# A change to a kernel

A Trainium2 kernel in Tile. Each change is traced through the code before it is run; then its result is given, and at the end why.

## The inputs

From the reference program:

~~~python
D_MODEL = 1024
BATCH = 1
SEQ = 1024
DEPTH = 2
N_META = 16
BLOCK = 128
PAD = BLOCK - N_META
MLA_HEADS = 8
MLA_NOPE = 64
MLA_ROPE = 32
MLA_QK = MLA_NOPE + MLA_ROPE
MLA_V = 64
Q_LORA = 384
KV_LORA = 256
ROPE_BASE = 10000.0
FOX_HEADS = 8
FOX_DIM = 64
CONV_WIDTH = 3
D_FF = 4 * D_MODEL
EPS = 1e-6
NEG = -1e30
N_EVEN = (DEPTH + 1) // 2
N_ODD = DEPTH // 2
ATTN_SPLITS = (Q_LORA, KV_LORA, MLA_ROPE, FOX_HEADS * FOX_DIM, FOX_HEADS * FOX_DIM, FOX_HEADS * FOX_DIM, FOX_HEADS)
ATTN_IN = Q_LORA + KV_LORA + MLA_ROPE + 3 * FOX_HEADS * FOX_DIM + FOX_HEADS
MIX_OUT = MLA_HEADS * MLA_V + FOX_HEADS * FOX_DIM
kernel_name = "hybrid_mla_fox_shortconv_trunk"
_drawn_inputs = setup_inputs
def setup_inputs(seed: int = 0) -> dict:
    key = jax.random.key(seed)
    ks = iter(jax.random.split(key, 32))
    def nrm(shape, scale):
        return jax.random.normal(next(ks), shape, jnp.float32) * scale
    def gain(shape):
        return 1.0 + 0.02 * jax.random.normal(next(ks), shape, jnp.float32)
    out_scale = (2.0 * DEPTH) ** -0.5
    return {
        "x": nrm((BATCH, SEQ, D_MODEL), 1.0),
        "meta_tokens": nrm((N_META, D_MODEL), 1.0),
        "g_mix": gain((DEPTH, D_MODEL)),
        "g_mlp": gain((DEPTH, D_MODEL)),
        "w_in_attn": nrm((N_EVEN, D_MODEL, ATTN_IN), D_MODEL ** -0.5),
        "g_cq": gain((N_EVEN, Q_LORA)),
        "w_uq": nrm((N_EVEN, Q_LORA, MLA_HEADS * MLA_QK), Q_LORA ** -0.5),
        "g_ckv": gain((N_EVEN, KV_LORA)),
        "w_ukv": nrm((N_EVEN, KV_LORA, MLA_HEADS * (MLA_NOPE + MLA_V)), KV_LORA ** -0.5),
        "g_q_mla": gain((N_EVEN, MLA_QK)),
        "g_k_mla": gain((N_EVEN, MLA_QK)),
        "g_q_fox": gain((N_EVEN, FOX_DIM)),
        "g_k_fox": gain((N_EVEN, FOX_DIM)),
        "b_forget": 2.0 + nrm((N_EVEN, FOX_HEADS), 0.1),
        "w_out_attn": nrm((N_EVEN, MIX_OUT, D_MODEL), MIX_OUT ** -0.5 * out_scale),
        "w_in_conv": nrm((N_ODD, D_MODEL, 3 * D_MODEL), D_MODEL ** -0.5),
        "conv_w": nrm((N_ODD, CONV_WIDTH, D_MODEL), CONV_WIDTH ** -0.5),
        "w_out_conv": nrm((N_ODD, D_MODEL, D_MODEL), D_MODEL ** -0.5 * out_scale),
        "w_mlp_up": nrm((DEPTH, D_MODEL, D_FF), D_MODEL ** -0.5),
        "w_mlp_down": nrm((DEPTH, D_FF, D_MODEL), D_FF ** -0.5 * out_scale),
    }
def setup_inputs(seed=0):
    import zlib
    import numpy as np
    out = dict(_drawn_inputs(seed))
    spreads = {}
    factors = {'g_mix': 3.743,
     'g_mlp': 3.4,
     'g_cq': 8.0,
     'g_ckv': 8.0,
     'g_q_mla': 8.0,
     'g_k_mla': 8.0,
     'g_q_fox': 8.0,
     'g_k_fox': 8.0,
     'b_forget': 64.0}
    for name, (base, spread) in spreads.items():
        noise = np.random.default_rng([zlib.crc32(name.encode()), seed]).standard_normal(out[name].shape)
        drawn = base * np.exp(spread * noise) if base else spread * noise
        out[name] = __import__('jax').numpy.asarray(drawn.astype(out[name].dtype))
    for name, factor in factors.items():
        out[name] = (out[name] * factor).astype(out[name].dtype)
    return out
~~~

## The kernel

This version passes the check below. Parts that the changes do not touch are left out, as marked.

~~~python
from contextlib import ExitStack
import numpy as np
import concourse.bass as bass
import concourse.tile as tile
from concourse import mybir
from concourse.masks import make_identity
from concourse._compat import with_exitstack
F32 = mybir.dt.float32
BF16 = mybir.dt.bfloat16
F32R = mybir.dt.float32r
AF = mybir.ActivationFunctionType
ALU = mybir.AluOpType
AX = mybir.AxisListType
PSUM = bass.MemoryType.PSUM
DRAM = bass.MemoryType.DRAM
P = 128
D = 1024
KD = 8
NM = 16
NT = 1040
C0 = 14
NC = NT - C0
NTT = 9
EPS = 1e-6
NEG = -1e30
BIG = 3.0e38
NQL, NKL = 384, 256
DFF = 4096
LAG = 3
ORDER = [(1, 2, 3, 4, 5, 6, 7, 8)] * 16
NS = 6
NPT = 10
FR = 28 / 56
LR = 1.3
PRE = 0
BT = 3
EV = lambda j, n: n % 3 == 0
TT = [(P * i, P) for i in range(8)] + [(1024, 16)]
def _split(n, most):
    parts = -(-n // most)
    w = -(-n // parts)
    w += w % 2
    return [(a, min(n, a + w)) for a in range(0, n, w)]
@with_exitstack
def trunk(ctx: ExitStack, tc: tile.TileContext, a: dict, out: bass.AP):
    nc = tc.nc
    V, S, G, T = nc.vector, nc.scalar, nc.gpsimd, nc.tensor
    def mm(ps, l, r, first, last):
        T.matmul(ps, lhsT=l, rhs=r, start=first, stop=last)
    def f(t):
        return t.bitcast(F32)
    def f32r(t):
        return t.bitcast(F32R)
    const = ctx.enter_context(tc.tile_pool(name="const", bufs=1))
    small = ctx.enter_context(tc.tile_pool(name="small", bufs=3))
    S.preload_act_table_set("natural_log_exp_and_others")
    ident = const.tile([P, P], F32, name="ident")
    make_identity(nc, ident)
    ones = const.tile([P, P], F32, name="ones")
    G.memset(ones, 1.0)
    gain = const.tile([P, 4, KD], F32, name="gain")
    nc.sync.dma_start(out=gain, in_=a["gain"])
    def rsqrt(out, var, n, scale, shape, tag, pool=small, w=None):
        e = V
        v = pool.tile(shape, F32, name="rs" + tag + "v")[:n]
        v = v if w is None else v[:, :w]
        e.tensor_scalar(out=v, in0=var, scalar1=scale, scalar2=EPS, op0=ALU.mult, op1=ALU.add)
        y = pool.tile(shape, F32, name="rs" + tag + "y")[:n]
        y = y if w is None else y[:, :w]
        S.activation(out=y, in_=v, func=AF.Ln)
        S.activation(out=y, in_=y, func=AF.Exp, scale=-0.5)
        t = pool.tile(shape, F32, name="rs" + tag + "t")[:n]
        t = t if w is None else t[:, :w]
        e.tensor_tensor(out=t, in0=y, in1=y, op=ALU.mult)
        e.tensor_tensor(out=t, in0=t, in1=v, op=ALU.mult)
        e.tensor_scalar(out=t, in0=t, scalar1=-0.5, scalar2=1.5, op0=ALU.mult, op1=ALU.add)
        e.tensor_tensor(out=out, in0=y, in1=t, op=ALU.mult)
    outs = ExitStack()
    with ExitStack() as att:
        ac = att.enter_context(tc.tile_pool(name="ac", bufs=1, side="right"))
        r = ac.tile([P, NTT], F32, name="r")
        kpe = ac.tile([P, NTT, 32], F32, name="kpe")
        sspe = ac.tile([P, NTT], F32, name="sspe")
        lat = ac.tile([P, 2, NTT], F32, name="lat")
        G.memset(lat, 1.0)
        lf = ac.tile([P, NTT, 8], F32, name="lf")
        G.memset(lf, 0.0)
        G.memset(kpe, 0.0)
        F0 = ac.tile([16, 8], F32, name="F0")
        Fq = ac.tile([P, 8, 8], F32, name="Fq")
        dr = ctx.enter_context(tc.tile_pool(name="dr", bufs=1, space=DRAM))
        frow_d = dr.tile([8, NT], F32, name="frow_d")
        c_d = dr.tile([NT, NQL + NKL], F32, name="c_d")
        mix_d = [dr.tile([P, NC], F32, name=f"mix_d{p}") for p in range(8)]
        fop_d = [dr.tile([8, P, NT], F32, name=f"fop_d{w}") for w in range(2)]
        qk_d = [dr.tile([8, P, NTT, 96], F32, name=f"qk_d{w}") for w in range(2)]
        v_d = [dr.tile([4, P, NTT, P], F32, name=f"v_d{w}") for w in range(2)]
        h_d = [dr.tile([P, NC], F32, name=f"h_d{m}") for m in range(KD)]
        op = att.enter_context(tc.tile_pool(name="op", bufs=8, side="right", reuse_waits="tile"))
        psum = att.enter_context(tc.tile_pool(name="psA", bufs=1, space=PSUM))
        banks = {"sc": 3, "tr": 3, "pq": 1, "av": 1}
        def bank(tag):
            return psum.tile([P, 512], F32, name=tag, bufs=banks[tag])
        with ExitStack() as s1:
            hg = s1.enter_context(tc.tile_pool(name="hg", bufs=1, side="right"))
            wst = s1.enter_context(tc.tile_pool(name="wst", bufs=4, side="right"))
            wsp = s1.enter_context(tc.tile_pool(name="wsp", bufs=11, side="right"))
            jk = s1.enter_context(tc.tile_pool(name="jk", bufs=2, side="right"))
            def weight(name, N, k):
                raw = wst.tile([P, 512], F32, name="wraw")[:, :N]
                nc.sync.dma_start(out=raw, in_=a[name][:, k, :])
                h = wsp.tile([P, 512], F32R, name="wH")[:, :N]
                l = wsp.tile([P, 512], F32R, name="wL")[:, :N]
                V.tensor_copy(out=h, in_=raw)
                G.tensor_tensor(out=l, in0=raw, in1=f(h), op=ALU.subtract)
                return h, l
            def weights(name, N):
                w = [weight(name, N, k) for k in range(KD)]
                return [x[0] for x in w], [x[1] for x in w]
            xs = ExitStack()
            xp = xs.enter_context(tc.tile_pool(name="xp", bufs=1))
            acc = [xp.tile([P, 9 * P], F32, name=f"acc{n}") for n in range(2)]
            for t, e in zip(acc, (G, V)):
                e.memset(t, 0.0)
            H, L, W0 = [], [], []
            part = [bank(t)[:, :296] for t in ("sc", "sc", "sc", "tr", "tr", "tr", "pq")]
            for k in range(KD):
                xk = xp.tile([P, NT], F32, name="xk", bufs=3)
                h = hg.tile([P, NT], F32R, name=f"hgH{k}")
                l = hg.tile([P, NT], F32R, name=f"hgL{k}")
                g = gain[:, 0, k:k + 1]
                cuts = (0, 256, 512, NT) if k == 0 else (0, NT)
                for n in range(len(cuts) - 1):
                    c = slice(cuts[n], cuts[n + 1])
                    nc.sync.dma_start(out=xk[:, c], in_=a["xT"][k][:, c])
                    if n == 0:
                        W0.append(weight("w_g0", 296, k))
                    S.activation(out=h[:, c], in_=xk[:, c], func=AF.Copy, scale=g)
                    V.scalar_tensor_tensor(out=l[:, c], in0=xk[:, c], scalar=g, in1=f(h)[:, c], op0=ALU.mult, op1=ALU.subtract)
                sq = xp.tile([P, NT], F32, name="xsq", bufs=2)
                S.activation(out=sq, in_=xk, func=AF.Square)
                (G, V)[k % 2].tensor_tensor(out=acc[k % 2][:, :NT], in0=acc[k % 2][:, :NT], in1=sq, op=ALU.add)
                H.append(h)
                L.append(l)
                for i in range(7):
                    for n, (x, w) in enumerate(((h, W0[k][0]), (h, W0[k][1]), (l, W0[k][0]))):
                        mm(part[i], x[:, P * i:P * i + P], w, k == 0 and n == 0, k == KD - 1 and n == 2)
            cs = ac.tile([P, NTT, 32], F32, name="cs")
            nc.scalar.dma_start(out=cs, in_=a["cossin"])
            grope = ac.tile([P, 2, 32], F32, name="grope")
            nc.scalar.dma_start(out=grope, in_=a["g_rope"].partition_broadcast(P))
            bfor = ac.tile([P, 8], F32, name="bfor")
            nc.scalar.dma_start(out=bfor, in_=a["b_forget"].partition_broadcast(P))
            gfox = ac.tile([P, 2, 64], F32, name="gfox")
            nc.scalar.dma_start(out=gfox, in_=a["g_fox"].partition_broadcast(P))
            gmla = ac.tile([P, 2], F32, name="gmla")
            V.memset(gmla, 1.0)
            nc.scalar.dma_start(out=gmla[0:64, :], in_=a["g_nope"])
            gc = ac.tile([P, 5], F32, name="gc")
# ... lines 160 to 162 left out
            for w in range(2):
                tb = ac.tile([P, NTT, 4, 16], F32, name=f"tab{w}")
                g1 = grope[:, w, 0:16].unsqueeze(1).broadcast_to([P, NTT, 16])
                g2 = grope[:, w, 16:32].unsqueeze(1).broadcast_to([P, NTT, 16])
                for n, (x0, g) in enumerate(((0, g1), (0, g2), (16, g2), (16, g1))):
                    V.tensor_tensor(out=tb[:, :, n, :], in0=cs[:, :, x0:x0 + 16], in1=g, op=ALU.mult)
                tab.append(tb)
            zmask = ac.tile([P, NT], BF16, name="zmask")
            G.memset(zmask, 0.0)
            G.affine_select(out=zmask[:, 912:], in_=zmask[:, 912:], compare_op=ALU.is_ge, fill=NEG, base=0,
                            pattern=[[-1, P]], channel_multiplier=1)
            identb = ac.tile([P, P], BF16, name="identb")
            V.tensor_copy(out=identb, in_=ident)
            maskb = zmask[:, 912:]
            tri = ac.tile([P, P], F32, name="tri")
            G.memset(tri, 1.0)
            G.affine_select(out=tri, in_=tri, compare_op=ALU.is_ge, fill=0.0, base=0, pattern=[[1, P]], channel_multiplier=-1)
            pss = bank("av")
            V.tensor_tensor(out=acc[0], in0=acc[0], in1=acc[1], op=ALU.add)
            for i in range(NTT):
# ... lines 183 to 185 left out
            r2 = small.tile([P, NTT], F32, name="r2", bufs=1)
            V.tensor_tensor(out=r2, in0=r, in1=r, op=ALU.mult)
            def project(i, WH, WL, N):
                t0, m = TT[i]
                ps = bank("sc")[:m, :N]
                n = 0
                for k in range(KD):
                    for x, w in ((H, WH), (H, WL), (L, WH)):
                        mm(ps, x[k][:, t0:t0 + m], w[k], n == 0, n == 23)
                        n += 1
                return ps
            def latent(ps, i, m, n, c0, which):
                j = jk.tile([P, 512], F32, name="jk")[:m, :n]
                S.activation(out=j, in_=ps, func=AF.Square, accum_out=lat[:m, which, i:i + 1])
                j = jk.tile([P, 512], F32, name="cr")[:m, :n]
                V.tensor_copy(out=j, in_=ps)
                nc.sync.dma_start(out=c_d[TT[i][0]:TT[i][0] + m, c0:c0 + n], in_=j)
            W = [x[0] for x in W0], [x[1] for x in W0]
            for i, (t0, m) in enumerate(TT):
                ps = part[i] if i < 7 else project(i, *W, 296)
                latent(ps[:, 0:NKL], i, m, NKL, NQL, 1)
                V.tensor_copy(out=kpe[:m, i, :], in_=ps[:, 256:288])
                V.tensor_copy(out=lf[:m, i, :], in_=ps[:, 288:296])
            V.tensor_tensor(out=kpe, in0=kpe, in1=r.unsqueeze(2).broadcast_to([P, NTT, 32]), op=ALU.mult)
            V.tensor_tensor(out=lf, in0=lf, in1=r.unsqueeze(2).broadcast_to([P, NTT, 8]), op=ALU.mult)
            V.tensor_tensor(out=lf, in0=lf, in1=bfor.unsqueeze(1).broadcast_to([P, NTT, 8]), op=ALU.add)
            fx = ExitStack()
            fp = fx.enter_context(tc.tile_pool(name="fp", bufs=1, reuse_waits="tile"))
            sh = [P, NTT, 8]
            az = fp.tile(sh, F32, name="az", bufs=1)
# ... lines 216 to 219 left out
            den = fp.tile(sh, F32, name="den", bufs=1)
# ... lines 221 to 223 left out
            s2 = fp.tile(sh, F32, name="s2", bufs=1)
# ... lines 225 to 231 left out
            j = fp.tile([P, NTT, 32], F32, name="pesq", bufs=1)
            V.tensor_tensor(out=j, in0=kpe, in1=kpe, op=ALU.mult)
            V.tensor_reduce(out=sspe, in_=j, axis=AX.X, op=ALU.add)
            kro = fp.tile([P, NTT, 32], F32, name="kro", bufs=1)
            V.tensor_tensor(out=kro, in0=kpe, in1=tab[1][:, :, 0:2, :].rearrange("p t a b -> p t (a b)"), op=ALU.mult)
            for w in range(2):
                V.tensor_tensor(out=j[:, :, 16 * w:16 * w + 16], in0=kpe[:, :, 16 - 16 * w:32 - 16 * w],
                                in1=tab[1][:, :, 2 + w, :], op=ALU.mult)
            V.tensor_tensor(out=kpe[:, :, 0:16], in0=kro[:, :, 0:16], in1=j[:, :, 0:16], op=ALU.subtract)
            V.tensor_tensor(out=kpe[:, :, 16:32], in0=kro[:, :, 16:32], in1=j[:, :, 16:32], op=ALU.add)
            W = weights("w_g1", NQL)
            for i, (t0, m) in enumerate(TT):
                ps = project(i, *W, NQL)
                latent(ps, i, m, NQL, 0, 0)
            for w, n in ((0, NQL), (1, NKL)):
                V.tensor_tensor(out=lat[:, w], in0=lat[:, w], in1=r2, op=ALU.mult)
                rsqrt(lat[:, w], lat[:, w], P, 1.0 / n, [P, NTT], "r")
                V.tensor_tensor(out=lat[:, w], in0=lat[:, w], in1=r, op=ALU.mult)
            frow = fp.tile([8, NT], F32, name="frow", bufs=1)
            pre = fp.tile([P, NTT, 8], F32, name="pre", bufs=1)
            G.memset(pre[:, 0, :], 0.0)
            for i in range(1, NTT):
                G.tensor_tensor(out=pre[:, i, :], in0=pre[:, i - 1, :], in1=lf[:, i - 1, :], op=ALU.add)
            pq = bank("av")
            for i0, i1 in ((0, 4), (4, 8), (8, 9)):
                ps = bank("tr")
                n = 0
                for i in range(i0, i1):
                    m = TT[i][1]
                    mm(ps[0:8, n:n + m], lf[:, i, :], tri[:, :m], True, False)
                    mm(ps[0:8, n:n + m], pre[:, i, :], ones[:, :m], False, True)
                    n += m
                V.tensor_copy(out=frow[:, P * i0:P * i0 + n], in_=ps[0:8, 0:n])
            T.transpose(pq[0:16, 64:72], frow[:, 0:16], ident[0:8, 0:8])
            for j_ in range(8):
                T.transpose(pq[:, 8 * j_:8 * j_ + 8], frow[:, 16 + P * j_:16 + P * j_ + P], ident[0:8, 0:8])
            V.tensor_copy(out=Fq.rearrange("p a b -> p (a b)"), in_=pq[:, 0:64])
            V.tensor_copy(out=F0, in_=pq[0:16, 64:72])
            V.tensor_scalar(out=frow, in0=frow, scalar1=-1.0, scalar2=None, op0=ALU.mult)
            nc.sync.dma_start(out=frow_d, in_=frow)
            fx.close()
            fs = s1.enter_context(tc.tile_pool(name="fs", bufs=2, reuse_waits="tile"))
            late = []
            def turn(w, t0, m, hl):
                ts = fs.tile([P, 8, P], F32, name="ts")
                for h0 in (0, 4):
                    pt = bank("tr")
                    for h in range(4):
                        T.transpose(pt[:, P * h:P * h + m], f(hl)[:, h0 + h, :], ident[:m, :m])
                    o = f32r(ts)[:, h0:h0 + 4, :m]
                    x = pt.rearrange("p (h t) -> p h t", t=P)[:, :, :m]
                    if h0:
                        V.tensor_copy(out=o, in_=x)
                    else:
                        S.copy(out=o, in_=x)
                nc.sync.dma_start(out=fop_d[w].rearrange("h p t -> p h t")[:, :, t0:t0 + m], in_=ts[:, :, :m])
            for w in range(2):
                W = weights(f"w_g{2 + w}", 512)
                for i, (t0, m) in enumerate(TT):
                    ps = project(i, *W, 512)
                    j = jk.tile([P, 512], F32, name="jk")[:m]
                    S.activation(out=j, in_=ps, func=AF.Square)
                    ss = small.tile([P, 8], F32, name="fss")[:m]
                    V.tensor_reduce(out=ss, in_=j.rearrange("p (h d) -> p h d", d=64), axis=AX.X, op=ALU.add)
                    V.tensor_scalar(out=ss, in0=ss, scalar1=r2[:m, i:i + 1], scalar2=None, op0=ALU.mult)
                    rr = small.tile([P, 8], F32, name="frr")[:m]
                    rsqrt(rr, ss, m, 1.0 / 64, [P, 8], "f")
                    V.tensor_scalar(out=rr, in0=rr, scalar1=r[:m, i:i + 1], scalar2=None, op0=ALU.mult)
                    x = jk.tile([P, 512], F32, name="cr")[:m].rearrange("p (h d) -> p h d", d=64)
                    V.tensor_tensor(out=x, in0=ps.rearrange("p (h d) -> p h d", d=64),
                                    in1=rr.unsqueeze(2).broadcast_to([m, 8, 64]), op=ALU.mult)
                    G.tensor_tensor(out=x, in0=x, in1=gfox[:m, w].unsqueeze(1).broadcast_to([m, 8, 64]), op=ALU.mult)
                    hl = fs.tile([P, 8, P], F32R, name="hl", bufs=3)[:m]
                    S.copy(out=hl[:, :, 0:64], in_=x)
                    G.tensor_tensor(out=hl[:, :, 64:128], in0=x, in1=f(hl)[:, :, 0:64], op=ALU.subtract)
                    late.append((w, t0, m, hl))
                    if len(late) > 2:
                        turn(*late.pop(0))
            W = weights("w_g4", 512)
            for i, (t0, m) in enumerate(TT):
                ps = project(i, *W, 512)
                if late:
                    turn(*late.pop(0))
                x = jk.tile([P, 512], F32, name="cr")[:m]
                S.activation(out=x, in_=ps, func=AF.Copy, scale=r[:m, i:i + 1])
                nc.scalar.dma_start(out=v_d[0].rearrange("r p i d -> p r i d")[:m, :, i], in_=x.rearrange("p (r d) -> p r d", d=P))
        tm = att.enter_context(tc.tile_pool(name="tm", bufs=2, side="right", reuse_waits="tile"))
        awork = att.enter_context(tc.tile_pool(name="awork", bufs=1, side="right", reuse_waits="tile"))
        Sb = [awork.tile([P, 9 * P], F32, name=f"Sb{n}") for n in range(NS)]
        wet = [0] * NS
        scount = [0]
        S0 = awork.tile([16, 16, 16], F32, name="S0")
        bias0 = awork.tile([16, 8, 16], F32, name="bias0")
        MS = 96.0 ** -0.5
        hq, vt = {}, {}
        def operand():
            return op.tile([P, NT], F32, name="op")
        def tokens(t, src):
            nc.sync.dma_start(out=t[:, 0:8], in_=src[:, 0:8])
            nc.sync.dma_start(out=t[0:16, 8], in_=src[0:16, 8])
        def values_load(h):
            if h % 2 == 0:
                vt[h // 2] = tm.tile([P, NTT, P], F32, name="v")
                tokens(vt[h // 2], v_d[1 - h // 8][h % 8 // 2])
        def first_scores(h, bias0, scale):
            ps = bank("sc")
            pp = hq[h][0]
            for x, (Q, K) in enumerate(pp):
                mm(ps[:, :256], Q[:, 0:P], K[:, 0:256], x == 0, x == len(pp) - 1)
            V.scalar_tensor_tensor(out=S0[:, h, :], in0=ps[0:16, 0:16], scalar=scale, in1=bias0, op0=ALU.mult, op1=ALU.add)
        def fox_prep(h):
            Q, K1, K2, nf = [operand() for _ in range(4)]
            w = h % 8
            nc.sync.dma_start(out=Q, in_=fop_d[0][w])
            nc.sync.dma_start(out=K1, in_=fop_d[1][w])
            nc.sync.dma_start(out=K2[0:64], in_=fop_d[1][w, 64:128])
            nc.sync.dma_start(out=K2[64:128], in_=fop_d[1][w, 0:64])
            nc.sync.dma_start(out=nf, in_=frow_d[w].partition_broadcast(P))
            Q, K1, K2 = f32r(Q), f32r(K1), f32r(K2)
            hq[h] = [(Q, K1), (Q, K2)], nf
# ... lines 352 to 357 left out
        def mla_prep(h):
# ... lines 359 to 361 left out
            for w in range(2):
                x.append(tm.tile([P, NTT, 96], F32, name=f"tm{w}"))
                tokens(x[w], qk_d[w][h])
            yield
            for w in range(2):
                h_, l_ = [f32r(operand()) for _ in range(2)]
                for i0, i1 in ((0, 4), (4, 8), (8, 9)):
                    ps = bank("tr")
                    for i in range(i0, i1):
                        m = TT[i][1]
                        T.transpose(ps[:96, P * (i - i0):P * (i - i0) + m], x[w][:m, i], ident[:m, :m])
                    n = sum(TT[i][1] for i in range(i0, i1))
                    c = slice(P * i0, P * i0 + n)
                    S.activation(out=h_[:96, c], in_=ps[:96, :n], func=AF.Copy, scale=gmla[:96, w:w + 1])
                    V.scalar_tensor_tensor(out=l_[:96, c], in0=ps[:96, :n], scalar=gmla[:96, w:w + 1], in1=f(h_)[:96, c],
                                           op0=ALU.mult, op1=ALU.subtract)
                    yield
                ops += [h_[:96], l_[:96]]
# ... lines 380 to 382 left out
        def softmax(h, j):
# ... lines 384 to 393 left out
            mx = small.tile([P, 4], F32, name="mx", bufs=6)
            n = 0
            for c0, c1 in _split(nk, 512):
                ps = bank("sc")
                w = max(c1 - c0, 256)
                dg = fox and c1 > q0
# ... lines 400 to 410 left out
            if fox:
                t = Fq[:, j - 1, h - 8:h - 7]
                nm = small.tile([P, 1], F32, name="nm", bufs=6)
                V.tensor_scalar(out=nm, in0=mx[:, n - 1:n], scalar1=t, scalar2=t, op0=ALU.subtract, op1=ALU.add)
            ls = small.tile([P, 1], F32, name="ls", bufs=6)
            S.activation(out=sb[:, :nk], in_=sb[:, :nk], func=AF.Exp, bias=nm, scale=-1.0, accum_out=ls)
# ... lines 417 to 420 left out
        def transposes(h, j, sb):
# ... lines 422 to 424 left out
            if j == base + 1:
                pts[h] = [[awork.tile([P, BT, 256], F32, name="pt", bufs=NPT) for _ in range(-(-(hv[1] + 1) // BT))]
                          for hv in halves]
            pt, jj = pts[h][x], halves[x].index(j)
            for b0 in range(0, j + 1, BT):
                b1 = min(j + 1, b0 + BT)
                ps = bank("tr")
                for b in range(b0, b1):
                    T.transpose(ps[:, P * (b - b0):P * (b - b0) + P], sb[:, P * b:P * b + P], ident)
                o = pt[b0 // BT][:, :b1 - b0, P * jj:P * jj + P]
                i = ps[:, :P * (b1 - b0)].rearrange("p (b q) -> p b q", q=P)
                if EV(j, b0 // BT):
                    V.tensor_copy(out=o, in_=i)
                else:
                    S.copy(out=o, in_=i)
            if j == base + 4:
                values(h, halves, pts.pop(h))
        def values(h, halves, pt):
            av = bank("av")
            v = vt[h // 2]
            plans = [[(i, P, 0, 256) for i in range(ja)] + [(i, P, 128, 256) for i in range(ja, jb)]
# ... lines 446 to 452 left out
            o = awork.tile([P, 256], F32, name="mixo", bufs=3)
            S.copy(out=o, in_=av[:, 0:256])
            dst = mix_d[h // 2][64 * (h % 2):64 * (h % 2) + 64]
            c = 2 + P * (halves[0][0] - 1)
# ... lines 457 to 459 left out
        def first_attend(h0):
            s0 = S0[:, h0:h0 + 8, :]
            v0 = awork.tile([16, 4, P], F32, name="v0")
            nc.sync.dma_start(out=v0, in_=v_d[1 - h0 // 8].rearrange("r p i d -> p r i d")[0:16, :, 0])
            mx0 = small.tile([16, 8], F32, name="mx0", bufs=1)
            V.tensor_reduce(out=mx0, in_=s0, axis=AX.X, op=ALU.max)
            V.tensor_tensor(out=s0, in0=s0, in1=mx0.unsqueeze(2).broadcast_to([16, 8, 16]), op=ALU.subtract)
            S.activation(out=s0, in_=s0, func=AF.Exp)
            V.tensor_reduce(out=mx0, in_=s0, axis=AX.X, op=ALU.add)
            V.reciprocal(out=mx0, in_=mx0)
            V.tensor_tensor(out=s0, in0=s0, in1=mx0.unsqueeze(2).broadcast_to([16, 8, 16]), op=ALU.mult)
            ps = bank("tr")
            for h in range(8):
                T.transpose(ps[0:16, 16 * h:16 * h + 16], s0[:, h, :], ident[:16, :16])
            pt0 = awork.tile([16, 8, 16], F32, name="pt0")
            V.tensor_copy(out=pt0.rearrange("p a b -> p (a b)"), in_=ps[0:16, 0:128])
            av = bank("av")
            for h in range(8):
                x = h % 2
                mm(av[64 * x:64 * x + 64, 2 * (h // 2):2 * (h // 2) + 2], v0[:, h // 2, 64 * x:64 * x + 64],
                   pt0[:, h, 14:16], True, True)
            o = awork.tile([P, 8], F32, name="mix0", bufs=1)
# ... lines 482 to 484 left out
        lat2 = ac.tile([P, 2, NTT], F32, name="lat2")
        spe = ac.tile([P, 2, NTT], F32, name="spe")
        V.tensor_tensor(out=lat2, in0=lat, in1=lat, op=ALU.mult)
        V.tensor_scalar(out=lat2, in0=lat2, scalar1=1.0 / 96, scalar2=None, op0=ALU.mult)
        V.memset(spe, EPS)
        V.tensor_scalar(out=spe[:, 1], in0=sspe, scalar1=1.0 / 96, scalar2=EPS, op0=ALU.mult, op1=ALU.add)
        def latent_heads():
            with ExitStack() as st:
                mw = st.enter_context(tc.tile_pool(name="mw", bufs=2, reuse_waits="tile"))
                for which, (k0, K, d) in enumerate(((0, 3, 96), (3, 2, 64))):
                    n4 = (4 * 96, 512)[which]
                    WH = mw.tile([P, 2304], F32R, name="mwH", bufs=1)[:, :2 * K * n4].rearrange("p (k n) -> p k n", k=K)
                    WL = mw.tile([P, 2304], F32R, name="mwL", bufs=1)[:, :2 * K * n4].rearrange("p (k n) -> p k n", k=K)
                    for k in range(K):
                        raw = mw.tile([P, 1024], F32, name="mraw")[:, :2 * n4]
                        nc.sync.dma_start(out=raw, in_=a[("w_uq", "w_ukv")[which]][k])
                        g = gc[:, k0 + k:k0 + k + 1]
                        S.activation(out=WH[:, k], in_=raw, func=AF.Copy, scale=g)
                        V.scalar_tensor_tensor(out=WL[:, k], in0=raw, scalar=g, in1=f(WH)[:, k], op0=ALU.mult, op1=ALU.subtract)
                        yield
                    cs_ = [None] * (NTT + 1)
                    def turn(i):
                        t0, m = TT[i]
                        cn = mw.tile([P, NQL], F32, name="cn")[:m, :P * K]
                        nc.sync.dma_start(out=cn, in_=c_d[t0:t0 + m, P * k0:P * (k0 + K)])
                        ps = bank("tr")
                        for k in range(K):
                            T.transpose(ps[:, P * k:P * k + m], cn[:, P * k:P * k + P], ident[:m, :m])
                        cH = mw.tile([P, 3, P], F32R, name="cH")[:, :K, :m]
                        cL = mw.tile([P, 3, P], F32R, name="cL")[:, :K, :m]
                        x = ps.rearrange("p (k t) -> p k t", t=P)[:, :K, :m]
                        S.copy(out=cH, in_=x)
                        V.tensor_tensor(out=cL, in0=x, in1=f(cH), op=ALU.subtract)
                        cs_[i] = cH, cL
                    turn(0)
                    for i, (t0, m) in enumerate(TT):
                        if i + 1 < NTT:
                            turn(i + 1)
                            yield
                        cH, cL = cs_[i]
                        qk = mw.tile([P, 8, 96], F32, name="qk")[:m]
                        ss = small.tile([P, 8], F32, name="mss")[:m]
                        if which:
                            vv = mw.tile([P, 512], F32, name="vv")[:m]
                        for quad in range(2):
                            ps = bank("pq")[:m, :n4]
                            n = 0
                            for k in range(K):
                                for x, w in ((cH, WH), (cH, WL), (cL, WH)):
                                    mm(ps, x[:, k], w[:, k, quad * n4:quad * n4 + n4], n == 0, n == 3 * K - 1)
                                    n += 1
                            hs = slice(4 * quad, 4 * quad + 4)
                            x = ps[:, :4 * d].rearrange("p (h d) -> p h d", d=d)
                            j = mw.tile([P, NQL], F32, name="mjk")[:m, :4 * d].rearrange("p (h d) -> p h d", d=d)
                            S.activation(out=j, in_=x, func=AF.Square)
                            S.copy(out=qk[:, hs, :d], in_=x)
                            if which:
                                S.activation(out=vv[:, 256 * quad:256 * quad + 256], in_=ps[:, 256:512], func=AF.Copy,
                                             scale=lat[:m, 1, i:i + 1])
                            V.tensor_reduce(out=ss[:, hs], in_=j, axis=AX.X, op=ALU.add)
                            yield
                        V.tensor_scalar(out=ss, in0=ss, scalar1=lat2[:m, which, i:i + 1], scalar2=spe[:m, which, i:i + 1],
                                        op0=ALU.mult, op1=ALU.add)
                        y, t, rr = [small.tile([P, 8], F32, name="m" + n)[:m] for n in "ytr"]
# ... lines 549 to 552 left out
                        V.tensor_scalar(out=t, in0=t, scalar1=-0.5, scalar2=1.5, op0=ALU.mult, op1=ALU.add)
                        V.scalar_tensor_tensor(out=rr, in0=y, scalar=lat[:m, which, i:i + 1], in1=t, op0=ALU.mult, op1=ALU.mult)
                        G.tensor_tensor(out=qk[:, :, :d], in0=qk[:, :, :d], in1=rr.unsqueeze(2).broadcast_to([m, 8, d]), op=ALU.mult)
                        if which:
                            V.tensor_tensor(out=rr, in0=y, in1=t, op=ALU.mult)
                            G.tensor_tensor(out=qk[:, :, 64:96], in0=kpe[:m, i, :].unsqueeze(1).broadcast_to([m, 8, 32]),
# ... lines 559 to 561 left out
                        else:
                            x1, x2 = qk[:, :, 64:80], qk[:, :, 80:96]
                            tb = [tab[0][:m, i, n, :].unsqueeze(1).broadcast_to([m, 8, 16]) for n in range(4)]
                            t1 = mw.tile([P, 8, 16], F32, name="t1")[:m]
                            t2 = mw.tile([P, 8, 16], F32, name="t2")[:m]
# ... lines 567 to 569 left out
                            G.tensor_tensor(out=x2, in0=x2, in1=tb[1], op=ALU.mult)
                            G.tensor_tensor(out=x1, in0=x1, in1=t1, op=ALU.subtract)
                            G.tensor_tensor(out=x2, in0=x2, in1=t2, op=ALU.add)
                        nc.scalar.dma_start(out=qk_d[which].rearrange("h p i d -> p h i d")[:m, :, i], in_=qk)
                        yield
        ALL = [(0, 342), (342, 684), (684, 1026)]
        op_ = None
        def mix(p, c0, c1):
            if c0 == 0:
                mixes[p] = [op_.tile([P, NC], F32R, name=n, bufs=4) for n in ("mixH", "mixL")]
            x = op_.tile([P, NC], F32, name="mixr", bufs=2)[:, c0:c1]
            nc.sync.dma_start(out=x, in_=mix_d[p][:, c0:c1])
            h, l = [t[:, c0:c1] for t in mixes[p]]
            S.copy(out=h, in_=x)
            G.tensor_tensor(out=l, in0=x, in1=f(h), op=ALU.subtract)
        mixes = {}
        def w_out(m, half):
            raw = op_.tile([P, 4, P], F32, name="woraw", bufs=2)
            nc.sync.dma_start(out=raw, in_=a["w_out_attn"][m, half])
            h = op_.tile([P, 4, P], F32R, name="woH", bufs=4)
            l = op_.tile([P, 4, P], F32R, name="woL", bufs=4)
            V.tensor_copy(out=h, in_=raw)
            (G if half else V).tensor_tensor(out=l, in0=raw, in1=f(h), op=ALU.subtract)
            return h, l
        def half_out(ps, w, half, c0, c1, ks=range(4)):
            for k in ks:
                H, L = mixes[4 * half + k]
                for n, (x, y) in enumerate(((H, w[0]), (L, w[0]), (H, w[1]))):
                    mm(ps, y[:, k, :], x[:, c0:c1], k == 0 and n == 0, k == 3 and n == 2)
        def partial(m, ps, src, c0, c1):
            x = op_.tile([P, 342], F32, name="hf", bufs=8)
            nc.sync.dma_start(out=x, in_=src)
            V.tensor_tensor(out=x, in0=x, in1=ps, op=ALU.add)
            nc.scalar.dma_start(out=h_d[m][:, c0:c1], in_=x)
        def fox_out():
# ... lines 605 to 607 left out
            for m in range(KD):
                w = w_out(m, 1)
                for c0, c1 in ALL:
                    ps = bank("pq")[:, :342]
                    half_out(ps, w, 1, c0, c1)
                    partial(m, ps, a["xT"][m][:, C0 + c0:C0 + c1], c0, c1)
# ... lines 614 to 619 left out
        def prep(h):
            return fox_prep(h) if h >= 8 else mla_prep(h)
# ... lines 622 to 627 left out
        for n, h in enumerate(heads):
            if n == 7:
                for _ in fill:
                    pass
                op_ = outs.enter_context(tc.tile_pool(name="outp", bufs=1, reuse_waits="tile"))
# ... lines 633 to 635 left out
            for j in ORDER[n]:
                for half in range(2):
                    if half == 0:
                        pend.append((h, j, softmax(h, j)))
                    elif len(pend) > LAG:
                        transposes(*pend.pop(0))
                        next(nxt, None)
                    credit += rate / 2
# ... lines 644 to 656 left out
        for m in range(KD):
            x = op_.tile([P, 342], F32, name="hf", bufs=8)
            nc.scalar.dma_start(out=x, in_=h_d[m][:, 0:342])
            first.append(x)
        for m in range(KD):
            w = w_out(m, 0)
            ps = bank(("sc", "pq", "sc", "sc")[m % 4])[:, :342]
            half_out(ps, w, 0, 0, 342)
            V.tensor_tensor(out=first[m], in0=first[m], in1=ps, op=ALU.add)
        mix(3, 514, NC)
    res = ctx.enter_context(tc.tile_pool(name="res", bufs=1, side="right", reuse_waits="tile"))
    mp = ctx.enter_context(tc.tile_pool(name="mp", bufs=8, space=PSUM))
    hn = ctx.enter_context(tc.tile_pool(name="hn", bufs=1, side="right", reuse_waits="tile"))
    hT = [res.tile([P, NC], F32, name=f"hT{k}") for k in range(KD)]
    REAL = [(2, 514), (514, 1026)]
    FOUR = [(2, 258), (258, 514), (514, 770), (770, 1026)]
    def wload(src):
        raw = wp.tile([P, KD, P], F32, name="raw", bufs=2)
        nc.sync.dma_start(out=raw, in_=src.rearrange("p (a b) -> p a b", b=P))
        h = wp.tile([P, KD, P], F32R, name="wH")
        l = wp.tile([P, KD, P], F32R, name="wL")
        V.tensor_copy(out=h, in_=raw)
        G.tensor_tensor(out=l, in0=raw, in1=f(h), op=ALU.subtract)
        return h, l
    def down(acts, wts, chunks, last=None, pool=None):
        def one(m, c0, c1):
            ps = mp.tile([P, 512], F32, name="mp")[:, :c1 - c0]
            n, most = 0, 3 * len(acts)
            for (xH, xL), (wH, wL) in zip(acts, wts):
                for x, w in ((xH, wH), (xL, wH), (xH, wL)):
                    mm(ps, w[:, m, :], x[:, c0:c1], n == 0, n == most - 1)
                    n += 1
            V.tensor_tensor(out=hT[m][:, c0:c1], in0=hT[m][:, c0:c1], in1=ps, op=ALU.add)
# ... lines 690 to 702 left out
    def follow(gi):
        H = [hn.tile([P, NC], F32R, name=f"nH{k}") for k in range(KD)]
        L = [hn.tile([P, NC], F32R, name=f"nL{k}") for k in range(KD)]
        R = hn.tile([P, NC], F32, name="R")
        nx.update(H=H, L=L, R=R)
        sums = {}
        def one(pool, m, c0, c1):
# ... lines 710 to 712 left out
            V.scalar_tensor_tensor(out=L[m][:, c0:c1], in0=x, scalar=g, in1=f(H[m])[:, c0:c1],
                                   op0=ALU.mult, op1=ALU.subtract)
            if m == 0:
                sums[c0] = hn.tile([P, 342], F32, name="sums", bufs=3)[:, :c1 - c0]
                S.activation(out=sums[c0], in_=x, func=AF.Square)
            else:
                sq = pool.tile([P, 512], F32, name="q")[:, :c1 - c0]
                S.activation(out=sq, in_=x, func=AF.Square)
                G.tensor_tensor(out=sums[c0], in0=sums[c0], in1=sq, op=ALU.add)
        def scale(c0, c1):
            w = c1 - c0
            ps = mp.tile([P, 512], F32, name="mp")[:, :w]
            mm(ps, ones, sums.pop(c0), True, True)
            rsqrt(R[:, c0:c1], ps, P, 1.0 / D, [P, 342], "n", hn, w)
        return one, scale
    one, scale = follow(1)
    dq = outs.enter_context(tc.tile_pool(name="dq", bufs=2, reuse_waits="tile"))
    for m in range(KD):
        nc.scalar.dma_start(out=hT[m][:, 342:], in_=h_d[m][:, 342:])
    for m in range(KD):
        S.copy(out=hT[m][:, 0:342], in_=first[m])
        one(dq, m, *ALL[0])
    for m in range(KD):
        w = w_out(m, 0)
        for c0, c1 in ALL[1:]:
            ps = mp.tile([P, 512], F32, name="mp")[:, :342]
# ... lines 739 to 745 left out
    wp = ctx.enter_context(tc.tile_pool(name="wp", bufs=5, reuse_waits="tile"))
    if "h0" in a:
        for p in range(8):
            nc.sync.dma_start(out=a["h0"][p], in_=hT[p])
    def up(H, L, w, c0, c1):
        ps = mp.tile([P, 512], F32, name="mp")[:, :c1 - c0]
        n = 0
        for k in range(KD):
            for x, y in ((H, w[0]), (L, w[0]), (H, w[1])):
                mm(ps, y[:, k, :], x[k][:, c0:c1], n == 0, n == 23)
                n += 1
        return ps
    def layer(gi, dchunks, lchunks, count, act, rows, last, rest):
        H, L, R = nx["H"], nx["L"], nx["R"]
        with ExitStack() as st:
            pool = st.enter_context(tc.tile_pool(name="act", bufs=4))
            tmp = st.enter_context(tc.tile_pool(name="atmp", bufs=4 if gi % 2 else 2))
            pend = None
            for c in range(count // 2 + 1):
                cur = []
                if c < count // 2:
                    cur.append(act(H, L, R, pool, tmp, 2 * c, rest if c == 0 else None))
                if pend is not None:
                    wts = [wload(rows[2 * c - 2]), wload(rows[2 * c - 1])]
# ... lines 770 to 773 left out
                if c < count // 2:
                    cur.append(act(H, L, R, pool, tmp, 2 * c + 1, None))
                pend = cur
    def mlp(i, chunks, lchunks, last, rest):
        def act(H, L, R, pool, tmp, m, rest):
            w = wload(a[f"w_up{i}"][m])
            aH = pool.tile([P, NC], F32R, name="aH")
            aL = pool.tile([P, NC], F32R, name="aL")
            for c0, c1 in chunks:
# ... lines 783 to 785 left out
                q = tmp.tile([P, 512], F32, name="q")[:, :c1 - c0]
                V.scalar_tensor_tensor(out=q, in0=ps, scalar=0.0, in1=R[:, c0:c1], op0=ALU.max, op1=ALU.mult)
                S.activation(out=q, in_=q, func=AF.Square)
                S.copy(out=aH[:, c0:c1], in_=q)
                (V if m == DFF // P - 1 else G).tensor_tensor(out=aL[:, c0:c1], in0=q, in1=f(aH)[:, c0:c1], op=ALU.subtract)
            return aH, aL
# ... lines 792 to 796 left out
    cw = const.tile([P, KD, 3], F32, name="cw")
    nc.scalar.dma_start(out=cw, in_=a["conv_w"])
    def conv(H, L, R, pool, tmp, m, rest):
        aH = pool.tile([P, NC], F32R, name="aH")
        aL = pool.tile([P, NC], F32R, name="aL")
        g = tmp.tile([P, NC], F32, name="cg", bufs=1)
        b = tmp.tile([P, NC], F32, name="cb", bufs=1)
# ... lines 804 to 806 left out
        for c0, c1 in ALL:
            t = tmp.tile([P, 342], F32, name="ct")
# ... lines 809 to 815 left out
        for c0, c1 in REAL:
            y = tmp.tile([P, 512], F32, name="q")
# ... lines 818 to 829 left out
    def nothing(*_):
        pass
    def store(_, m, c0, c1):
        nc.scalar.dma_start(out=out[m, :, c0 - 2:c1 - 2], in_=hT[m][:, c0:c1])
# ... lines 834 to 836 left out
    def blocks(w):
        return w.reshape(-1, P, w.shape[1]).transpose(1, 0, 2)
    def tiles(w):
        return w.reshape(KD, P, -1, P).transpose(2, 1, 0, 3).reshape(-1, P, D)
# ... lines 841 to 867 left out
def kernel(**inputs):
    import concourse.bacc as bacc
    from concourse.bass_utils import run_bass_kernel_spmd
    arrays = layouts(**{n: np.asarray(v) for n, v in inputs.items()})
    nc = bacc.Bacc("TRN2", target_bir_lowering=False, num_devices=1)
    aps = {n: nc.dram_tensor(n, v.shape, mybir.dt.from_np(v.dtype), kind="ExternalInput").ap() for n, v in arrays.items()}
    out = nc.dram_tensor("out_0_dram", (KD, P, 1024), F32, kind="ExternalOutput").ap()
    with tile.TileContext(nc, schedule_with_timeline_sim=True) as tc:
        trunk(tc, aps, out)
    r = run_bass_kernel_spmd(nc, [arrays], core_ids=[0])
    return np.ascontiguousarray(np.asarray(r.results[0]["out_0_dram"]).reshape(D, 1024).T)[None]
~~~

## The check

Each version is built for the chip and then run in the instruction-level simulator with its race detector on. The run must end, and the outputs must be finite and agree with the reference within bounds. A version can fail by a data race, a semaphore race, a deadlock, NaN or inf, wrong values, a read of memory that it has not written, or a refusal by the build. The simulator fills memory that was never written with NaN and refuses most reads of bytes that still belong to an earlier tile. Tile gives a tile its slot at its first write; tiles of one tag take their slots in the order in which the code first writes them, while other ready work may be reordered; a deadlock over slots is found when the kernel is built. The race detector takes semaphore waits and drains, with what follows from them, as order. Queue order serves between TensorE's matmuls and transposes, except in the row-tile case below; on another engine it does not order a compute instruction's write after an earlier compute instruction's read, whatever the distance. It also counts as data races, when nothing orders them, two engines on one PSUM bank and 32-partition quadrant, reads included; two matmuls from different row tiles of one tiling mode into one bank and quadrant; and two Pool instructions in which different Q7 cores both read or both write the same 16 partitions, the cores being counted from each operand's start partition. A wait on an engine's compute instruction covers its earlier compute instructions. Most reads of SBUF or PSUM bytes last written under another tensor's name are refused, padding included.

## Change 1, to the kernel above

~~~diff
--- before.py
+++ after.py
@@ -90,7 +90,7 @@
         Fq = ac.tile([P, 8, 8], F32, name="Fq")
         dr = ctx.enter_context(tc.tile_pool(name="dr", bufs=1, space=DRAM))
         frow_d = dr.tile([8, NT], F32, name="frow_d")
-        c_d = dr.tile([NT, NQL + NKL], F32, name="c_d")
+        c_d = [dr.tile([5, P, NT], F32, name=f"c_d{n}") for n in "HL"]
         mix_d = [dr.tile([P, NC], F32, name=f"mix_d{p}") for p in range(8)]
         fop_d = [dr.tile([8, P, NT], F32, name=f"fop_d{w}") for w in range(2)]
         qk_d = [dr.tile([8, P, NTT, 96], F32, name=f"qk_d{w}") for w in range(2)]
@@ -194,16 +194,30 @@
                         mm(ps, x[k][:, t0:t0 + m], w[k], n == 0, n == 23)
                         n += 1
                 return ps
-            def latent(ps, i, m, n, c0, which):
+            def latent(ps, i, m, n, which):
                 j = jk.tile([P, 512], F32, name="jk")[:m, :n]
                 S.activation(out=j, in_=ps, func=AF.Square, accum_out=lat[:m, which, i:i + 1])
-                j = jk.tile([P, 512], F32, name="cr")[:m, :n]
+                j = jk.tile([P, 512], F32, name="cr", bufs=2)[:m, :n]
                 V.tensor_copy(out=j, in_=ps)
-                nc.sync.dma_start(out=c_d[TT[i][0]:TT[i][0] + m, c0:c0 + n], in_=j)
+                late.append((i, m, j, n // P, 3 * which))
+            def turn_latent(i, m, j, K, k0):
+                ps = bank("tr")
+                for k in range(K):
+                    T.transpose(ps[:, P * k:P * k + m], j[:, P * k:P * k + P], ident[:m, :m])
+                x = ps.rearrange("p (k t) -> p k t", t=P)[:, :K, :m]
+                h, l = [jk.tile([P, 3, P], F32, name=n)[:, :K, :m] for n in ("lh", "ll")]
+                S.copy(out=f32r(h), in_=x)
+                V.tensor_tensor(out=f32r(l), in0=x, in1=h, op=ALU.subtract)
+                t0 = TT[i][0]
+                for d, t in zip(c_d, (h, l)):
+                    nc.sync.dma_start(out=d[k0:k0 + K].rearrange("k p t -> p k t")[:, :, t0:t0 + m], in_=t)
+            late = []
             W = [x[0] for x in W0], [x[1] for x in W0]
             for i, (t0, m) in enumerate(TT):
                 ps = part[i] if i < 7 else project(i, *W, 296)
-                latent(ps[:, 0:NKL], i, m, NKL, NQL, 1)
+                if i > 1:
+                    turn_latent(*late.pop(0))
+                latent(ps[:, 0:NKL], i, m, NKL, 1)
                 V.tensor_copy(out=kpe[:m, i, :], in_=ps[:, 256:288])
                 V.tensor_copy(out=lf[:m, i, :], in_=ps[:, 288:296])
             V.tensor_tensor(out=kpe, in0=kpe, in1=r.unsqueeze(2).broadcast_to([P, NTT, 32]), op=ALU.mult)
@@ -242,7 +256,8 @@
             W = weights("w_g1", NQL)
             for i, (t0, m) in enumerate(TT):
                 ps = project(i, *W, NQL)
-                latent(ps, i, m, NQL, 0, 0)
+                turn_latent(*late.pop(0))
+                latent(ps, i, m, NQL, 0)
             for w, n in ((0, NQL), (1, NKL)):
                 V.tensor_tensor(out=lat[:, w], in0=lat[:, w], in1=r2, op=ALU.mult)
                 rsqrt(lat[:, w], lat[:, w], P, 1.0 / n, [P, NTT], "r")
@@ -271,6 +286,8 @@
             nc.sync.dma_start(out=frow_d, in_=frow)
             fx.close()
             fs = s1.enter_context(tc.tile_pool(name="fs", bufs=2, reuse_waits="tile"))
+            for x in late:
+                turn_latent(*x)
             late = []
             def turn(w, t0, m, hl):
                 ts = fs.tile([P, 8, P], F32, name="ts")
@@ -297,7 +314,7 @@
                     rr = small.tile([P, 8], F32, name="frr")[:m]
                     rsqrt(rr, ss, m, 1.0 / 64, [P, 8], "f")
                     V.tensor_scalar(out=rr, in0=rr, scalar1=r[:m, i:i + 1], scalar2=None, op0=ALU.mult)
-                    x = jk.tile([P, 512], F32, name="cr")[:m].rearrange("p (h d) -> p h d", d=64)
+                    x = jk.tile([P, 512], F32, name="cr", bufs=2)[:m].rearrange("p (h d) -> p h d", d=64)
                     V.tensor_tensor(out=x, in0=ps.rearrange("p (h d) -> p h d", d=64),
                                     in1=rr.unsqueeze(2).broadcast_to([m, 8, 64]), op=ALU.mult)
                     G.tensor_tensor(out=x, in0=x, in1=gfox[:m, w].unsqueeze(1).broadcast_to([m, 8, 64]), op=ALU.mult)
@@ -312,7 +329,7 @@
                 ps = project(i, *W, 512)
                 if late:
                     turn(*late.pop(0))
-                x = jk.tile([P, 512], F32, name="cr")[:m]
+                x = jk.tile([P, 512], F32, name="cr", bufs=2)[:m]
                 S.activation(out=x, in_=ps, func=AF.Copy, scale=r[:m, i:i + 1])
                 nc.scalar.dma_start(out=v_d[0].rearrange("r p i d -> p r i d")[:m, :, i], in_=x.rearrange("p (r d) -> p r d", d=P))
         tm = att.enter_context(tc.tile_pool(name="tm", bufs=2, side="right", reuse_waits="tile"))
@@ -505,16 +522,10 @@
                     cs_ = [None] * (NTT + 1)
                     def turn(i):
                         t0, m = TT[i]
-                        cn = mw.tile([P, NQL], F32, name="cn")[:m, :P * K]
-                        nc.sync.dma_start(out=cn, in_=c_d[t0:t0 + m, P * k0:P * (k0 + K)])
-                        ps = bank("tr")
-                        for k in range(K):
-                            T.transpose(ps[:, P * k:P * k + m], cn[:, P * k:P * k + P], ident[:m, :m])
-                        cH = mw.tile([P, 3, P], F32R, name="cH")[:, :K, :m]
-                        cL = mw.tile([P, 3, P], F32R, name="cL")[:, :K, :m]
-                        x = ps.rearrange("p (k t) -> p k t", t=P)[:, :K, :m]
-                        S.copy(out=cH, in_=x)
-                        V.tensor_tensor(out=cL, in0=x, in1=f(cH), op=ALU.subtract)
+                        cH, cL = [mw.tile([P, 3, P], F32, name=n, bufs=3)[:, :K, :m] for n in ("cH", "cL")]
+                        for d, t in zip(c_d, (cH, cL)):
+                            nc.sync.dma_start(out=t, in_=d[k0:k0 + K].rearrange("k p t -> p k t")[:, :, t0:t0 + m])
+                        cH, cL = f32r(cH), f32r(cL)
                         cs_[i] = cH, cL
                     turn(0)
                     for i, (t0, m) in enumerate(TT):
~~~

### Trace

**Step 1. The diff by hunk.**
- Hunk 1: `c_d` changes from one DRAM tile `[1040, 640]` to two `[5, 128, 1040]` tiles, H and L.
- Hunk 2: `latent` queues `(i, m, j, n // P, 3 * which)` in `late`. `turn_latent` takes a `"tr"` bank, transposes K blocks, makes `lh`/`ll` in pool `jk`, and stores both. The first loop pops when `i > 1`.
- Hunk 3: the `w_g1` loop pops once each trip, then appends.
- Hunk 4: the leftovers are flushed after `fs` opens, and `late` is emptied.
- Hunks 5 and 6: `cr` states `bufs=2`, already the pool's count.
- Hunk 7: `turn(i)` in `latent_heads` loads `cH` and `cL` by DMA, three slots each. `cn`, its bank and its transposes go.

**Step 2. Queue counts.** The first loop appends nine items and pops on i = 2..8, seven times, leaving two. The second appends nine and pops nine, leaving two. The flush takes those two. Each pop at trip i takes item i-2, and the second loop's first pops take kv items 7 and 8. No pop meets an empty list, and none is lost.

**Step 3. Indices.** With which = 1: K = 256 // 128 = 2 and k0 = 3, rows 3..4. With which = 0: K = 384 // 128 = 3 and k0 = 0, rows 0..2. The reader uses (k0, K) = (0, 3) and (3, 2), the same rows. Tokens are t0..t0+m, 0..1039 over nine trips, the last with m = 16. Every byte read back is written under the same tile names, and Tile tracks the DRAM dependence.

**Step 4. Operands.** Is the split legal and unchanged in value? The transposes take `[m, 128]` F32 to `[128, m]` in PSUM. ScalarE and VectorE read that bank, and VectorE has one PSUM input plus one SBUF input. `h` is written through `f32r(h)` and subtracted as F32, which is the old arithmetic. The copied bytes keep their rounding through DMA, and the reader only bitcasts them. This closes by the lines `S.copy(out=f32r(h), in_=x)` and `cH, cL = f32r(cH), f32r(cL)`.

**Step 5. Space while `xp` is open.** New `lh` and `ll` cost 2 × 2 × 1536 = 6144 B.
- hg: 16 × 4160 = 66560. wst: 8192. wsp: 22 × 2048 = 45056. jk: 8192 + 6144 = 14336. Sum 134144.
- ac, rounded to 32 B per tile: 64 + 1152 + 64 + 96 + 288 + 32 + 256 + 1152 + 256 + 32 + 512 + 32 + 32 + 4608 + 2080 + 256 + 512 + 96 + 96 = 11616. op: 8 × 4160 = 33280. Running sum 179040.
- const: 512 + 512 + 128 + 96 = 1248. small: 64 + 576 + 480 + 192 + 192 + 192 + 32 + 384 = 2112. Sum 182400.
- xp: 9216 + 12480 + 8320 = 30016. Total 212416.

The Trainium skill's SBUF page gives about 208 KiB usable. That leaves only a few hundred bytes. The margin is thin, and lines 160 to 162 and 183 to 185 are left out, but the printed tiles fit. In `mw`, removing `cn` frees 2 × 1536 B and the third slots of `cH` and `cL` add 2 × 1536 B, so its size does not move.

**Step 6. Slots of `cr` in the first loop.** Trip 0 writes cr0 into slot 0 and trip 1 writes cr1 into slot 1. Neither has any reader except its own `turn_latent`: the old DMA inside `latent` is gone. Trip 2 pops item 0 first, then writes cr2, which needs slot 0. So cr2 waits on the transposes of item 0. In code order this looks sound, if item 0 can be transposed.

**Step 7. Can item 0 get its bank?** `turn_latent` calls `bank("tr")`, and `banks = {"sc": 3, "tr": 3, "pq": 1, "av": 1}` gives that tag three slots. The list `part = [bank(t)[:, :296] for t in ("sc", "sc", "sc", "tr", "tr", "tr", "pq")]` places part[0..2] in `sc`, part[3..5] in `tr` and part[6] in `pq`. All were first written in the k = 0 trip of the weights loop, long before. `pss` uses `"av"`, and nothing printed releases a `tr` slot between.

The fourth `tr` tile is item 0's `ps`, requested at i = 2. It needs part[3], part[4] or part[5] released. Part[3] is read only at trip 3: `ps = part[i] if i < 7 else ...`, then the Square, `V.tensor_copy(out=j, in_=ps)`, and the copies into `kpe` and `lf`.

**Step 8. Could reordering free part[3] early?** The Square of part[3] might be moved ahead. The copy into cr3 cannot: `cr` has two slots and its tiles are first written in code order, so cr3 comes after cr2. cr2 needs the slot of cr0, released by item 0's transposes. The loop is:
- transposes of item 0 wait for a `tr` bank;
- a `tr` bank waits for all readers of part[3], the copy into cr3 among them (part[4] and part[5] wait for cr4 and cr5, later still);
- cr3 waits for cr2 in tag order, and besides for cr1's slot, released only by item 1's transposes;
- cr2 waits for the transposes of item 0.

The cycle is closed on every order. Other tags do not offer a way out: the `pq` and `sc` banks are separate, and a tile of tag `tr` cannot take one of them. Neither `jk`, which has two slots and an immediate reader, nor `lh`/`ll` takes part.

**Step 9. Did the earlier code meet the same hold?** There cr0's only reader was the DMA to `c_d`, which needs no PSUM bank. cr2 and cr3 followed freely, so part[3..5] drained at trips 3..5, and the first later `tr` request was in the `frow` block. The hold is new with hunk 2.

**Step 10. Remaining places.** In the second loop, `part` has gone; item i-2 is transposed before cr takes its slot, and `tr` has three free banks, so that part would run. At the flush, the last two items are turned before hunk 5's `cr` tiles are written. In `latent_heads`, `turn(i + 1)` is written before trip i's matmuls; two live pairs fit in three slots. These close.

**Step 11. Forecast.** The values, rows and operands hold. The thin SBUF margin is a lesser risk. The circular wait between the two `cr` slots and the three `tr` banks held by part[3..5] occurs at i = 2 on every schedule, and the build should find it as a deadlock over slots.

Verdict before the run: it deadlocks (chance of passing: 3 in 100).

### Result

The version deadlocked.

~~~text
DeadlockException: Deadlock detected!
Tile cr_518 (needed by I-519, InstTensorCopy from kernel.py::201) is waiting for a slot of tag 'cr' (without tag= or offset=, a tile's tag is its name) of pool 'jk' (bufs=2); all of that tag's slots are held by cr_497, cr_503.
Tile tr_507 (needed by I-508, InstMatmult from kernel.py::206) is waiting for a slot of tag 'tr' (without tag= or offset=, a tile's tag is its name) of pool 'psA' (bufs=3); all of that tag's slots are held by tr_139, tr_140, tr_141.
Tile sc_753 (needed by I-754, InstMatmult from kernel.py::49) is waiting for a slot of tag 'sc' (without tag= or offset=, a tile's tag is its name) of pool 'psA' (bufs=3); all of that tag's slots are held by sc_138, sc_582, sc_622.
Tile wH_1219 (needed by I-1221, InstTensorCopy from kernel.py::114) is waiting for a slot of tag 'wH' (without tag= or offset=, a tile's tag is its name) of pool 'wsp' (bufs=11); all of that tag's slots are held by wH_1201, wH_1207, wH_1213, wH_707, wH_713, wH_719, wH_725, wH_731, wH_737, wH_743, wH_749.
Tile wraw_1241 (needed by I-1242, InstDMACopy from kernel.py::111) is waiting for a slot of tag 'wraw' (without tag= or offset=, a tile's tag is its name) of pool 'wst' (bufs=4); all of that tag's slots are held by wraw_1217, wraw_1223, wraw_1229, wraw_1235.
If the tiles on a line above must be live at the same time, raise bufs= for their tag or give some of them another tag.
  line 886, in kernel: with tile.TileContext(nc, schedule_with_timeline_sim=True) as tc:
~~~

## Trying a fix

Steps 7 and 8 found it: `tr_507` is item 0's bank in `turn_latent`, `tr_139` to `tr_141` are part[3] to part[5], and `cr_518` is trip 2's copy behind `cr_497` and `cr_503`. The `tr` parts must drain before the first pop; the other lines follow.

~~~diff
--- before.py
+++ after.py
@@ -214,7 +214,8 @@
             late = []
             W = [x[0] for x in W0], [x[1] for x in W0]
-            for i, (t0, m) in enumerate(TT):
+            for i in (3, 4, 5, 0, 1, 2, 6, 7, 8):
+                m = TT[i][1]
                 ps = part[i] if i < 7 else project(i, *W, 296)
-                if i > 1:
+                if len(late) > 1:
                     turn_latent(*late.pop(0))
                 latent(ps[:, 0:NKL], i, m, NKL, 1)
~~~

Items 3 and 4 fill the two `cr` slots, and their reads release two `tr` banks before item 3 is transposed. Item 5's copy then follows. The loop still pops seven items and leaves 7 and 8, and no tile is added. All rows are addressed by their own i, so values stay. The remaining risk is a second fault in the later flush, the DRAM round trip or left-out lines. Chance of passing: 88 in 100.

The patched version passed the check.

The pass confirms the reordered drain, the values, the DRAM round trip and the flush in the simulator; the patched version was not run on a chip. The patch cures the fault, keeps the whole change and adds no tile. It gives up only the ascending drain order. The cause's "must drain before the first pop" is false: one free bank is enough, and part[5] is still undrained at that pop.

## Why change 1 failed

The rule that decides is that a tile takes its slot at its first write, and that tiles of one tag are first written in code order. It comes from the check's text; the message names the waiting tiles and the holders of their slots. Before the change the same `part` list was safe, because each `cr` tile of `latent` was read by a DMA that needs no PSUM bank.

On a chip. The build stops while the instructions are being ordered, so no program exists and nothing reaches a chip.

The trace in hindsight. The forecast was right, by the right cause. Step 8 decided it by joining the two `cr` slots to the three `tr` banks, with steps 6 and 7 supplying the holders that the message names. One clause of step 8 is false, without effect on the forecast: in `latent` the `jk` tile has no reader at all, as only its `accum_out` is used. The 212416 B total of step 5 recounts correctly from printed tiles; that step rested partly on left-out lines. The patched version makes the same allocations, so its pass settles the space doubt, as well as the values and the later loops of steps 2, 4 and 10 for the simulator. The trace did not foresee the waits on `sc`, `wH` and `wraw`, which likely follow from the cycle.

To carry over. When a tile's reader changes from a DMA to a transpose that needs a PSUM bank, list which live tiles hold that bank's tag at the first request, and check that at least one of them can be released without that transpose having run, also by way of a slot which the tile to be transposed still holds.
